# A change to a kernel

A Trainium2 kernel in raw Bass. Each change is traced through the code before it is run; then its result is given, and at the end why.

## The inputs

From the reference program:

~~~python
D_MODEL = 1024
BATCH = 1
SEQ = 512
DEPTH = 1
HEAD_DIM = 64
Q_BLOCK = 128
A_HEADS = 4
A_PATTERNS = ((128, 1), (512, 4), (2048, 16))
A_GROUPS = 3
A_WIDTH = A_HEADS * HEAD_DIM
B_HEADS = 4
B_WIDTH = B_HEADS * HEAD_DIM
IDX_HEADS = 4
IDX_DIM = 64
TOPK_MAX = 256
C_HEADS = 4
C_WIDTH = C_HEADS * HEAD_DIM
C_LORA_W = 32
C_LORA_A = 32
C_LORA_G = 64
C_LORA_V = 16
C_IN = 3 * C_WIDTH + C_LORA_W + C_LORA_A + C_LORA_G
C_GN_EPS = 64e-5
D_HEADS = 4
D_INNER = D_HEADS * HEAD_DIM
D_GROUPS = 2
D_STATE = 64
D_CONV = 4
D_CHUNK = 128
D_XBC = D_INNER + 2 * D_GROUPS * D_STATE
D_NORM_EPS = 1e-5
N_BRANCH = 4
BRANCH_WIDTH = 256
N_EXPERT_GROUPS = 4
EXPERTS_PER_GROUP = 8
N_EXPERTS = N_EXPERT_GROUPS * EXPERTS_PER_GROUP
TOP_K_EXPERTS = 2
D_EXPERT = 512
MOE_BLOCK = 128
LN_EPS = 1e-5
DEEPNORM_ALPHA = (2 * DEPTH) ** 0.25
DEEPNORM_BETA = (8 * DEPTH) ** -0.25
IN_WIDTH = sum(size for _, size in IN_SEGMENTS)
_first_inputs = first_inputs
_narrow_inputs = first_inputs
def setup_inputs(seed=0):
    out = dict(first_inputs(seed))
    for name, value in second_inputs(seed + 1).items():
        if name != "x":
            out[name + "_2"] = value
    return out
def setup_inputs(seed=0):
    import zlib
    import numpy as np
    out = dict(_drawn_inputs(seed))
    spreads = {}
    factors = {'ctx_2': 8.0,
     'c_ctx_2': 5.579,
     'b_ada_2': 8.0,
     'g_attn_2': 8.0,
     'w_in_2': 3.884,
     'g_qa_2': 8.0,
     'w_uq_2': 8.0,
     'g_kva_2': 8.0,
     'w_ukv_2': 6.491,
     'g_mla_q_2': 8.0,
     'g_mla_k_2': 8.0,
     'g_na_q_2': 8.0,
     'g_na_k_2': 8.0,
     'rpb_2': 8.0,
     'w_mla_o_2': 6.539,
     'w_na_o_2': 4.628,
     'w_out_2': 3.965,
     'g_mlp_2': 6.758}
    for name, (base, spread) in spreads.items():
        noise = np.random.default_rng([zlib.crc32(name.encode()), seed]).standard_normal(out[name].shape)
        drawn = base * np.exp(spread * noise) if base else spread * noise
        out[name] = jnp.asarray(drawn.astype(out[name].dtype))
    for name, factor in factors.items():
        out[name] = (out[name] * factor).astype(out[name].dtype)
    return out
~~~

## The kernel

This version passes the check below. Parts that the changes do not touch are left out, as marked.

~~~python
from contextlib import ExitStack
import concourse.bass as bass
from concourse import mybir
F32 = mybir.dt.float32
I32 = mybir.dt.int32
U32 = mybir.dt.uint32
ALU = mybir.AluOpType
ACT = mybir.ActivationFunctionType
AX = mybir.AxisListType.X
P = 128
BANK = 512
BANKS = 8
T = 512
TT = T // P
D = 1024
DK = D // P
HD = 64
RING = 4
DEEP = 5
TILE = DK * BANK
# ... lines 21 to 42 left out
        self.nc, self.A, self.out, self.groups = nc, A, out, 0
# ... lines 44 to 50 left out
    def __init__(self, pe, evac, on, tile=None, after=(), needs=(), other=None, pool="", reads=(), dma=False):
        self.dma = dma
        self.pe, self.evac, self.on, self.tile, self.other = pe, evac, on, tile, other
        self.after, self.needs, self.pool, self.reads = tuple(after), tuple(needs), pool, tuple(reads)
class Entry:
    def __init__(self, head, parts, n, turns, masks=None):
        self.head, self.parts, self.n, self.turns, self.masks = head, parts, n, turns, masks
class Quad:
    def __init__(self, steps, weigh, out, width):
        self.steps, self.weigh, self.out, self.width = steps, weigh, out, width
# ... lines 61 to 78 left out
        self.eng, self.sem, self.n = eng, sem, 0
# ... lines 80 to 83 left out
    def post(self, ins):
        self.n += 1
        ins.then_inc(self.sem, 1)
# ... lines 87 to 91 left out
        self.sig = Signals(self.nc, self.name)
        return self
    def sb(self, name, shape, dt=F32):
        return self.ctx.enter_context(self.nc.sbuf_tensor(f"{self.name}_{name}", shape, dt))
# ... lines 96 to 102 left out
        self.tiles, self.groups_done = tiles, groups_done
# ... lines 104 to 112 left out
        self.landed = [nc.alloc_semaphore(name=f"weights_landed{s}") for s in range(max(slots))]
        self.issued, self.taken = 0, 0
        self.last_group = {}
    def view(self, i):
        _, k, n = self.tiles[i]
        return self.bufs[self.slot[i]][:, 0:k * n].rearrange("p (k n) -> p k n", k=k)
# ... lines 119 to 135 left out
def group(pe, evac, on, tile=None, after=(), needs=(), other=None, pool="", reads=(), dma=False):
    return Group(pe, evac, on, tile, after, needs, other, pool, reads, dma)
# ... lines 138 to 146 left out
PAIRED_BANKS = {"scores": [(0, 2), (2, 2)], "": [(b, 1) for b in range(4, BANKS)]}
def products(M, name, groups, tiles=0, pools=ALL_BANKS, extra=None):
    nc, W = M.nc, M.weights
    sig, base = Signals(nc, name), M.groups
# ... lines 151 to 153 left out
    made = []
# ... lines 155 to 175 left out
        for on in "vsg":
# ... lines 177 to 234 left out
def move(eng, out, in_, scale=None):
    if on_scalar(eng):
        return eng.activation(out, in_, ACT.Copy, scale=1.0 if scale is None else scale)
    if scale is None:
        return eng.tensor_copy(out, in_)
    return eng.tensor_scalar(out, in_, scale, None, ALU.mult)
def matmuls(pe, out, pairs):
    for j, (lhsT, rhs) in enumerate(pairs):
        last = pe.matmul(out, lhsT, rhs, start=(j == 0), stop=(j == len(pairs) - 1))
    return last
def column_groups(M, tile, c0, width, xT, out, on="v", scale=None, rows=T, evac=None, needs=()):
# ... lines 246 to 250 left out
        def pe(pe_, bank, r0=r0, n=n):
            return matmuls(pe_, bank[0:width, 0:n],
                           [(w[:, j, c0:c0 + width], xT[:, j, r0:r0 + n]) for j in range(k)])
        def ev(eng, bank, link, r0=r0, n=n):
            if evac:
                return evac(eng, bank[0:width, 0:n], link, r0, n)
            return move(eng, out[:, r0:r0 + n], bank[0:width, 0:n], scale)
        groups.append(group(pe, ev, on, tile, needs=needs))
    return groups
def row_groups(M, tile, c0, width, xT, outs, on="vs", rows=T, evac=None, needs=()):
# ... lines 261 to 264 left out
        def pe(pe_, bank, t=t):
            return matmuls(pe_, bank[:, 0:width],
                           [(xT[:, j, t * P:(t + 1) * P], w[:, j, c0:c0 + width]) for j in range(k)])
        def ev(eng, bank, link, t=t):
            if evac:
                return evac(eng, bank[:, 0:width], link, t)
            return move(eng, outs(t), bank[:, 0:width])
        groups.append(group(pe, ev, on[t % len(on)], tile, needs=needs))
    return groups
def transposes(M, src, dst, rows, cols, on="vs", evac=None, needs=None):
    groups = []
    for j in range(cols):
        for t0 in range(0, rows, 4):
            n = min(4, rows - t0)
            def pe(pe_, bank, j=j, t0=t0, n=n):
                for t in range(n):
                    last = pe_.transpose(bank[:, t * P:(t + 1) * P], src(t0 + t, j), M.ident[:, :])
                return last
            def ev(eng, bank, link, j=j, t0=t0, n=n):
                if evac:
                    return evac(eng, bank[:, 0:n * P], link, j, t0, n)
                return move(eng, dst(j, t0, n), bank[:, 0:n * P])
# ... lines 287 to 289 left out
def attend(M, st, name, quads, heads, nk, chunks, bufs=None, pool="scores"):
    slots = 3
    S, PT = bufs or (st.sb(f"{name}_S", [P, slots, heads, nk]), st.sb(f"{name}_PT", [P, 2, 2, chunks, 2 * P]))
# ... lines 293 to 295 left out
    scale = st.sb(f"{name}_scale", [P, 4, heads])
    steps = [(q, x, entries) for q, quad in enumerate(quads) for x, entries in enumerate(quad.steps)]
    N = len(steps)
    masked = steps[0][2][0].masks is not None
    scored, maxed, exped, normed, turned, weighed = {}, {}, {}, {}, {}, {}
    def score(i):
        entries = steps[i][2]
        def pe(pe_, bank):
            for j in range(len(entries[0].parts)):
                for e, entry in enumerate(entries):
                    c0, q, k, n = entry.parts[j]
                    last = pe_.matmul(bank[:, e * BANK + c0:e * BANK + c0 + n], q, k, start=True, stop=True)
            return last
# ... lines 309 to 337 left out
        def ev(dve, _, link):
            link(dve.reciprocal(scale[:, i % 4, :], total[:, i % 4, :]))
            for e, entry in enumerate(steps[i][2]):
                s = S[:, i % slots, e, 0:entry.n]
                last = dve.tensor_scalar(s, s, scale[:, i % 4, e:e + 1], None, ALU.mult)
            return last
# ... lines 344 to 346 left out
        turned[i] = []
# ... lines 348 to 387 left out
    order = []
    for i in range(-2, N + 1):
        now = []
# ... lines 391 to 409 left out
    nc, sig = M.nc, st.sig
# ... lines 411 to 426 left out
            small = st.sb("small", [WIN, 3, 2 * WIN])
# ... lines 428 to 448 left out
    nc, sig = M.nc, st.sig
# ... lines 450 to 453 left out
    gs = transposes(M, lambda t, j: x_rows[:, t, j * P:(j + 1) * P],
                    lambda j, t0, n: M.xT[:, j, t0 * P:(t0 + n) * P], TT, DK)
    first = gs[0].pe
# ... lines 457 to 459 left out
    gs[0].pe = first_pe
# ... lines 461 to 475 left out
    t0 = M.weights.taken
    nq = A_G * A_W
    gs = []
    for lo in range(0, 2 * nq, P):
        g, x = (lo % nq) // A_W, (lo % nq) // P
        dst, scale = (qT, HD ** -0.5) if lo < nq else (kT, None)
        def ev(eng, bank, link, r0, n, g=g, x=x, dst=dst, scale=scale):
            out = dst[:, x, :]
            if g:
                c = 4 if g == 1 else 16
                out, bank = class_order(out, g), bank.rearrange("p (i c) -> p i c", c=c)
            return move(eng, out, bank, scale)
        gs += column_groups(M, t0 + 3 * (lo // BANK), lo % BANK, P, M.xT, None, "vs"[(lo // P) % 2], evac=ev)
# ... lines 489 to 503 left out
                eng, v[:, t, g * A_W:(g + 1) * A_W], bank[:, 0:A_W]), "vs"[t % 2], tile))
# ... lines 505 to 507 left out
    gs, done = [], []
    for pair in range(2):
        for g, tiles in ((0, (0, 1)), (0, (2, 3)), (1, range(TT)), (2, range(TT))):
# ... lines 511 to 549 left out
    work = st.sb("work", [P, TT, A_H])
# ... lines 551 to 554 left out
    gs, out, in_ = [], [[], []], []
# ... lines 556 to 567 left out
    def of(g, n):
        return stats[:, 0, :, :, n] if g == 0 else nat[:, g - 1, :, :, n]
# ... lines 570 to 600 left out
    PT = st.sb("PT", [P, 2, A_COLS])
    gs, weighed = [], []
    scales, turns = [], []
    for h in range(A_H):
        def scale(dve, _, link, h=h):
# ... lines 606 to 613 left out
    order = [0, 1, 2, 3, 4, 5, 6] + list(range(7, 15))
    for h in range(A_H):
        pair, side = h // 2, h % 2
        mine = []
        for a, b in ((0, 4), (4, 7), (7, 11), (11, 15)):
            def pe(pe_, bank, h=h, a=a, b=b):
                for x in range(a, b):
                    last = pe_.transpose(bank[:, (x - a) * P:(x - a + 1) * P],
                                         S[:, h, order[x] * P:(order[x] + 1) * P], M.ident[:, :])
                return last
# ... lines 624 to 629 left out
        def weigh(pe, bank, pair=pair):
# ... lines 631 to 647 left out
        weighed.append(group(weigh, lambda eng, bank, link, pair=pair: move(eng, oT[:, pair, :], bank), "v",
                             needs=turns[h - 1] + turns[h]))
# ... lines 650 to 652 left out
    t0 = M.weights.taken
    gs = []
    for c in range(4):
        gs += column_groups(M, t0, c * P, P, M.xT, (qT if c < 2 else kT)[:, c % 2, :], "vs"[c % 2],
                            HD ** -0.5 if c < 2 else None)
    gs += row_groups(M, t0 + 3, 0, B_W, M.xT, lambda t: v[:, t, :])
    for c in range(2):
        gs += column_groups(M, t0 + 3, B_W + c * P, P, M.xT, iqT[:, c, :], "vs"[c])
    w = M.weights.view(t0 + 6)
    def both(pe, bank):
        for j in range(DK):
            for half in (0, HD):
                last = pe.matmul(bank[half:half + HD, :], w[:, j, 0:HD], M.xT[:, j, :], start=j == 0, stop=j == DK - 1)
        return last
# ... lines 667 to 672 left out
    first = group(None, lambda dve, _, link: dve.tensor_copy(mask[:, 0, 0:P], M.causal[:, :]), "v")
# ... lines 674 to 678 left out
            def pe(pe_, bank, t=t, h=h, n=n):
                half = slice((h % 2) * HD, (h % 2 + 1) * HD)
                return pe_.matmul(bank[:, 0:n], iqT[half, h // 2, t * P:n], ikT[half, 0:n], start=True, stop=True)
# ... lines 682 to 689 left out
        def choose(dve, _, link, t=t, n=n):
# ... lines 691 to 703 left out
        qT, kT = qk[:, 0, :, :], qk[:, 1, :, :]
# ... lines 705 to 707 left out
        S = big[:, 0:A_H * A_COLS].rearrange("p (h n) -> p h n", h=A_H)
# ... lines 709 to 744 left out
        quads = []
        for pair in range(2):
# ... lines 747 to 764 left out
def row_bcast(dram, n):
    return bass.AP(dram.tensor, dram.offset, [[0, P], [1, n]])
def rwkv_masks(M, st, upper, upper_eq, level, reset, heads, pair):
    def masks(pool):
        link = Chain(pool, st.sig["masks"])
# ... lines 770 to 792 left out
    nc, A = M.nc, M.A
# ... lines 794 to 798 left out
        heads = sf.sb("heads", [P, P])
        pair = sf.sb("pair", [P, 2])
        reset = sf.sb("reset", [P, T])
        cols = sf.sb("cols", [P, 5, 2])
# ... lines 803 to 823 left out
    nc, A = M.nc, M.A
# ... lines 825 to 872 left out
                        def ev(eng, bank, link, dst=dst, par=par, t2=t2, mask=mask):
                            return eng.tensor_tensor(
                                dst[:, par, t2:t2 + 2, :, :].rearrange("p t h n -> p (t h) n"),
                                bank.rearrange("p (x n) -> p x n", n=P),
                                mask[:, :].unsqueeze(1).to_broadcast([P, 4, P]), ALU.mult)
# ... lines 878 to 892 left out
    nc, sig = M.nc, Signals(M.nc, "c_oper")
# ... lines 894 to 896 left out
    a, kk, tmp = steps[3], steps[4], steps[5]
# ... lines 898 to 948 left out
            dve.tensor_tensor(tmp[:, :, :], kk[:, :, :], kk[:, :, :], ALU.mult).then_inc(sig["squares"], 1)
# ... lines 950 to 982 left out
    nc, sig = M.nc, Signals(M.nc, "c_double")
# ... lines 984 to 1065 left out
    nc, sig = M.nc, Signals(M.nc, "c_scan")
# ... lines 1067 to 1158 left out
    nc, A, sig = M.nc, M.A, Signals(M.nc, "c_norm")
# ... lines 1160 to 1165 left out
    vh = v_rows[:, :, :].rearrange("p t (h n) -> p (t h) n", n=HD)
# ... lines 1167 to 1450 left out
            def ev(eng, bank, link):
                if n == 0:
                    return eng.tensor_tensor(merged[:, t, cols], s, bank, ALU.mult)
                link(eng.tensor_tensor(tmp[:, x, :], s, bank, ALU.mult))
                return eng.tensor_tensor(merged[:, t, cols], merged[:, t, cols], tmp[:, x, :], ALU.add)
# ... lines 1456 to 1479 left out
        def pe(pe_, bank, j=j):
            for i in range(2):
                for t in range(2):
                    last = pe_.transpose(bank[:, (2 * i + t) * P:(2 * i + t + 1) * P],
                                         src[:, 2 * r + t, (j + i) * P:(j + i + 1) * P], M.ident[:, :])
            return last
        def ev(eng, bank, link, j=j):
            both = bank.rearrange("p (k n) -> p k n", k=2)
            if evac is None:
                return move(eng, dst[:, j:j + 2, r * T // 2:(r + 1) * T // 2], both)
            link.post(evac(eng, dst[:, j, r * T // 2:(r + 1) * T // 2], both[:, 0, :], j))
            return evac(eng, dst[:, j + 1, r * T // 2:(r + 1) * T // 2], both[:, 1, :], j + 1)
        gs.append(group(pe, ev, on[len(gs) % len(on)], needs=needs, after=after))
    return gs
def row_quarters(xT):
    half = DK // 2
    return [xT[:, k * half:(k + 1) * half, r * T // 2:(r + 1) * T // 2] for r in range(2) for k in range(2)]
# ... lines 1497 to 1503 left out
def four_sums(buf):
    half, rows = DK // 2, T // 2
    return [buf[:, i * half * rows:(i + 1) * half * rows].rearrange("p (k n) -> p k n", k=half) for i in range(4)]
def two_sums(bufs):
    return [b.rearrange("p (k n) -> p k n", k=DK // 2) for b in bufs]
# ... lines 1509 to 1788 left out
NBLK = NE // 2 + SPARE
# ... lines 1790 to 1989 left out
def combine_groups(M, st, x, loaded):
# ... lines 1991 to 2003 left out
    def gains(sp):
        sp.dma_start(g[:, 0, :], row_bcast(A["ln2_g"][0], D)).then_inc(sig["ln2_in"], 16)
        sp.dma_start(g[:, 1, :], row_bcast(A["ln2_b"][0], D)).then_inc(sig["ln2_in"], 16)
# ... lines 2007 to 2034 left out
TC = CTX // P
TA = (T + CTX) // P
MH, QK, NOPE, ROPE = 8, 96, 64, 32
Q_LORA, KV_LORA = 768, 256
# ... lines 2039 to 2041 left out
NA_W = 512
DFF = 4 * D
GRID_W, ROWS = 64, 8
EPS = 1e-6
RPB_H, RPB_W = 15, 31
WIN = 16
RPB_RUN = (RPB_W + 16) * 8
LAYERS = 2
# ... lines 2050 to 2061 left out
        tiles += weight_tiles(A["w_ff1_2"][l], 0, DFF)
        for k in range(4):
            tiles += weight_tiles(A["w_ff2_2"][l, k * D:(k + 1) * D], 0, D)
    return tiles
# ... lines 2066 to 2072 stand in the diff
    sq, before = [b[:, 0:heads * d] for b in share.bufs], share.last
    ss = st.sb(f"{name}_ss", [P, tiles, heads])
# ... lines 2075 to 2081 stand in the diff
        return act.activation(rs[:, t, :], ss[:, t, :], ACT.Sqrt, bias=M.eps[:, :], scale=1.0 / d)
    def square(act, link, t):
        if load is not None:
            act.wait_ge(load(t), 16)
# ... lines 2086 to 2089 left out
    def scale(dve, link, t):
# ... lines 2091 to 2111 left out
    squares, sums, roots, scales, turns = [], [], [], [], []
    for t in range(tiles):
# ... lines 2114 to 2121 left out
        scales.append(group(None, lambda eng, _, link, t=t: scale(eng, link, t), "v",
                            after=((roots if heads > 1 else squares)[t],)))
        if rope is not None and t < TT:
            turns.append(group(None, lambda eng, _, link, t=t: turn(eng, link, t), "g",
# ... lines 2126 to 2135 stand in the diff
        if bias is None:
            return eng.activation(out, in_, ACT.Copy, scale=scale)
        return eng.activation(out, in_, ACT.Identity, scale=scale, bias=bias)
    if bias is None:
# ... lines 2140 to 2211 left out
def stream_norm(M, layers, x):
    nc, A = M.nc, M.A
    with Stage(nc, "norm_in") as st:
# ... lines 2215 to 2218 left out
        def load(sp):
            for t in range(TT):
                sp.dma_start(x_in[:, t, :], M.x1[t * P:(t + 1) * P, :]).then_inc(sig[f"x{t}"], 16)
            for l in range(LAYERS):
                sp.dma_start(g[:, 2 * l, :], A["g_attn_2"][l]).then_inc(sig["small"], 16)
                sp.dma_start(g[:, 2 * l + 1, :], A["g_mlp_2"][l]).then_inc(sig["small"], 16)
# ... lines 2225 to 2229 left out
        def gain(eng, link, l, n, out):
            if l == 0 and n == 0:
                eng.wait_ge(sig["small"], 16 * 2 * LAYERS)
# ... lines 2233 to 2239 left out
        with nc.Block() as block:
            @block.sync
            def _(sp):
                rows = M.x_lat.rearrange("(c t b) d -> b c t d", b=2, t=TT)
                for b in range(2):
                    sp.dma_start(rows[b], x_in[b * GRID_W:(b + 1) * GRID_W, 0:TT, :]).then_inc(sig["saved"], 16)
# ... lines 2246 to 2259 left out
    def ev(eng, bank, link, j, t0, n):
        dst = hT[:, j, t0 * P:(t0 + n) * P]
        if by_row:
            dst = dst.rearrange("p (c r) -> p r c", r=ROWS)
            bank = bank.rearrange("p (r c) -> p r c", r=ROWS)
        return scaled(eng, dst, bank, gain[:, j, s:s + 1], mod[:, shift + j, s:s + 1])
    return transposes(M, lambda t, j: x[:, t, j * P:(j + 1) * P], None, tiles, DK, evac=ev, needs=needs)
def head_transposes(M, x, dst, tiles, scale=None, made=None):
    gs = []
    for h in range(MH):
        for t0 in range(0, tiles, 4):
            n = min(4, tiles - t0)
            def pe(pe_, bank, h=h, t0=t0, n=n):
                for t in range(n):
                    last = pe_.transpose(bank[0:QK, t * P:(t + 1) * P], x[:, t0 + t, h * QK:(h + 1) * QK],
                                         M.ident[:, :])
                return last
            gs.append(group(pe, lambda eng, bank, link, h=h, t0=t0, n=n: move(
# ... lines 2278 to 2382 stand in the diff
    gs = []
    for x in range(MH // 2):
        def pe(pe_, bank, x=x):
            if x == 0:
# ... lines 2387 to 2400 left out
    def load(pool):
# ... lines 2402 to 2431 left out
def neighbourhood_attention(M, L, l, hT, yT, sums):
    nc, A = M.nc, M.A
    with Stage(nc, f"na{l}") as st:
# ... lines 2435 to 2440 left out
        with Stage(nc, f"na_in{l}") as si:
# ... lines 2442 to 2444 left out
            def masks(pool):
# ... lines 2446 to 2450 left out
                pool.sem_inc(si.sig["flip_made"], 1)
# ... lines 2452 to 2461 left out
            def landed(sp):
                sp.wait_ge(si.sig["context"], 32)
# ... lines 2464 to 2535 left out
    def ev(eng, bank, link, t, half):
        cols = slice(half * BANK, (half + 1) * BANK)
        link(eng.tensor_tensor(bank, bank, gt[:, cols], ALU.mult))
        return eng.tensor_tensor(x[:, t, cols], x[:, t, cols], bank, ALU.add)
# ... lines 2540 to 2543 left out
    def ev(eng, bank, link):
        if on_scalar(eng):
            link(eng.activation(dst, bank, ACT.Relu))
            return eng.activation(dst, dst, ACT.Square)
        link(eng.tensor_scalar(dst, bank, 0.0, None, ALU.max))
        return eng.tensor_tensor(dst, dst, dst, ALU.mult)
# ... lines 2550 to 2568 left out
def first_product(M, t0, hT, hidden, sums, top, rest, gate):
    W = M.weights
    half, rows, size = DK // 2, T // 2, TILE // 2
    pairs = DFF // BANK // 2
    S = [sums[:, i * size:(i + 1) * size].rearrange("p (k n) -> p k n", k=half) for i in range(2)]
# ... lines 2574 to 2577 left out
    def a(p):
        return [W.view(t0 + 2 * p + x)[:, k * half:(k + 1) * half, :] for x in range(2) for k in range(2)]
# ... lines 2580 to 2594 left out
        def ev(dve, _, link):
            if i == 1:
                W.arrived(dve, t0 + 2 * p)
                W.arrived(dve, t0 + 2 * p + 1)
            return left_sum(i, link, dve, S, *a(p))
# ... lines 2600 to 2615 left out
    for p in range(pairs):
# ... lines 2617 to 2660 left out
        if p + 1 < pairs:
            s2 = left(p + 1, 2, (p3[1],), (s1,))
# ... lines 2663 to 2668 left out
def second_product(M, t0, hidden, hT, gt, sums, x_rows, pieces, ended, gate):
    W = M.weights
    half, rows, size = DK // 2, T // 2, TILE // 2
    parts = DFF // D
    R = [sums[:, i * size:(i + 1) * size].rearrange("p (k n) -> p k n", k=half) for i in range(2)]
    S = [sums[:, (4 + i) * size // 2:(5 + i) * size // 2].rearrange("p (k n) -> p k n", k=half) for i in range(2)]
    free = [hT[:, k, :] for k in range(DK)] + [sums[:, 3 * size + i * BANK:3 * size + (i + 1) * BANK] for i in range(6)]
    order = ("1", "2", "5", "6", "7", "3", "4")
    V = {(n, x): free[2 * i + x] for i, n in enumerate(order) for x in range(2)}
    def a(k):
        return [hidden[:, DK * k + half * j:DK * k + half * (j + 1), r * rows:(r + 1) * rows]
                for r in range(2) for j in range(2)]
    def b(k):
        return [W.view(t0 + 2 * k + x)[:, half * j:half * (j + 1), :] for j in range(2) for x in range(2)]
    def product(k, x, left, right, ev, on, needs, after=()):
# ... lines 2684 to 2691 stand in the diff
                W.arrived(dve, t0 + 2 * k)
                W.arrived(dve, t0 + 2 * k + 1)
            return right_sum(i, link, dve, R, *b(k))
        return group(None, ev, "v", reads=reads, after=after)
    gs, before = [], {}
    s1, r1 = left(0, 1, (ended["5"],), pieces[0]), right(0, 1, (ended["7"],))
    s2, r2 = left(0, 2, (ended["6"],), (s1,)), right(0, 2, (ended["3"],), (r1,))
    early = [s1, s2, r1], [r2]
    for k in range(parts):
        a11, a12, a21, a22 = a(k)
        b11, b12, b21, b22 = b(k)
        ends, now = k == parts - 1, {}
# ... lines 2704 to 2716 left out
        def finish(dve, link, v, x, i, j):
            cols, out = slice(j * BANK, (j + 1) * BANK), x_rows[:, 2 * i + x, j * BANK:(j + 1) * BANK]
# ... lines 2719 to 2733 left out
        def c12(dve, link, x):
# ... lines 2735 to 2737 left out
        def both(n, left, right, needs, then=None, after=lambda x: ()):
            gs.extend(add(n, x, left, right, needs, then if ends else None, after(x) if ends else ())
                      for x in range(2))
        both("1", a11, b11, pieces[k])
        both("2", a12, b21, (), c11, lambda x: (now["1", x], *gate))
# ... lines 2743 to 2753 stand in the diff
        both("7", S[0], R[0], (s3, r3), c22)
        s1, r1 = left(k + 1, 1, (now["7", 1],)), right(k + 1, 1, (now["7", 1],))
        gs += [s1, r1]
        both("3", S[1], b22, (s4,), c12)
        s2 = left(k + 1, 2, (now["3", 1],), (s1,))
# ... lines 2759 to 2765 left out
def halves_normed(M, st, name, x, made, xn, sq):
    made = [tuple(m) for m in made]
    work, scales = [], []
# ... lines 2769 to 2774 left out
def layer_output(M, layers, l, hT, y):
    L, last, W = layers[l], l == LAYERS - 1, M.weights
    with Stage(M.nc, f"out{l}") as st:
        hidden = st.sb("hidden", [P, DFF // P, T])
        sums = st.sb("sums", [P, 9 * BANK * 2])
        gt = st.sb("gt", [P, D])
        flat = hidden[:, :, :].rearrange("p k n -> p (k n)")
        t0 = W.taken
        R = two_sums([flat[:, i * TILE // 2:(i + 1) * TILE // 2] for i in range(2)])
        sg = flat[:, TILE:2 * TILE].rearrange("p (x i n) -> p x i n", x=2, i=4)
        S = four_sums(flat[:, 2 * TILE:3 * TILE])
# ... lines 2786 to 2801 left out
        top, rest = (half_transposes(M, merged, hT, r, needs=complete[r]) for r in range(2))
        gs += blocks[1][0] + loaded[0:2] + sum(blocks[1][1:4], []) + top + blocks[1][4] + loaded[2:4]
        parts = sg
        def done(dve, link, part, t, half):
            cols = slice(half * BANK, (half + 1) * BANK)
# ... lines 2807 to 2809 left out
        out, ends, _ = seven(M, t0 + 6, t0 + 7, quarters, S, made, R, p1, lambda x_, i, j: parts[:, x_, 2 * i + j, :],
# ... lines 2811 to 2816 left out
        work, scaled_ = halves_normed(M, st, "rms", x, [(ends[t, 0], ends[t, 1]) for t in range(TT)], xn, squares)
        def evac(eng, dst, bank, j):
# ... lines 2819 to 2824 left out
        first, pieces, ended = first_product(M, t0 + 8, hT, hidden, sums, top2, rest2, gate2)
        early, second, ready, now = second_product(M, t0 + 16, hidden, hT, gt, sums, x, pieces, ended, gate2)
        gs += first[:-2] + early[0] + first[-2:] + early[1] + second
        def target(t):
            if last:
                return M.out[0].rearrange("(r u c) d -> u c r d", u=TT, c=WIN)[t]
            return stream_rows(M, t)
        stores = [group(None, lambda act, _, link, t=t: act.dma_start(target(t), x[:, t, :]), "s", after=ready[t],
# ... lines 2833 to 2840 stand in the diff
            old = (now["7", 0], now["7", 1])
            top, rest = (half_transposes(M, xn2, hT, r, needs=scaled_[r], after=old, evac=evac) for r in range(2))
            tail = [gs.index(now["7", 0]), gs.index(now["4", 0])]
            gs[tail[0]:] = (work[0][0] + gs[tail[0]:tail[0] + 1] + work[0][1] + gs[tail[0] + 1:] + top
# ... lines 2845 to 2863 left out
def deep_order():
    pairs, total = NE // 2, sum(CTX_COSTS)
    places = [2 * (pairs * sum(CTX_COSTS[:i]) // total) + 1 for i in range(len(CTX_COSTS))]
    order = []
# ... lines 2868 to 2871 left out
def context_sections(M, st, tile):
# ... lines 2873 to 2882 left out
    S = rows[:, 0:3 * CTX].rearrange("p (s h n) -> p s h n", s=3, h=1)
# ... lines 2884 to 2892 left out
    def load(sp):
        for t in range(TC):
            sp.dma_start(x[:, t, :], A["ctx_2"][0][t * P:(t + 1) * P, :]).then_inc(sig[f"x{t}"], 16)
        for i, (name, l) in enumerate((("g_attn_2", 0), ("g_mlp_2", 0), ("g_attn_2", 1))):
            sp.dma_start(g[:, i, :], A[name][l]).then_inc(sig["small"], 16)
        for i, (name, l) in enumerate((("g_mla_q_2", 0), ("g_mla_k_2", 0), ("g_mla_k_2", 1))):
            sp.dma_start(head_gain[:, i, :], row_bcast(A[name][l], QK)).then_inc(sig["small"], 16)
        sp.dma_start(low_gain[:, 0:6], A["g_qa_2"][0]).then_inc(sig["small"], 16)
        for l in range(2):
            sp.dma_start(low_gain[:, 6 + 2 * l:8 + 2 * l], A["g_kva_2"][l]).then_inc(sig["small"], 16)
        for i, (name, l) in enumerate((("g_na_q_2", 0), ("g_na_k_2", 0), ("g_na_k_2", 1))):
            for p0 in (0, HD):
                sp.dma_start(na_gain[p0:p0 + HD, i:i + 1], A[name][l].rearrange("n -> n ()")
                             ).then_inc(sig["small"], 16)
    def gains(dve, _, link):
        dve.wait_ge(sig["small"], 15 * 16)
# ... lines 2909 to 3035 left out
                def pe(pe_, bank, w=w, c=c):
                    for half in range(2):
                        last = matmuls(pe_, bank[:, half * CTX:(half + 1) * CTX],
                                       [(w[:, j, (c + half) * P:(c + half + 1) * P], hT[:, j, :]) for j in range(DK)])
                    return last
# ... lines 3041 to 3078 left out
def second_block(M):
    nc, A = M.nc, M.A
    with Stage(nc, "layers") as st:
# ... lines 3082 to 3086 left out
        with Stage(nc, "norm1") as sn:
            x = sn.sb("x", [P, TT, D])
            stream_norm(M, layers, x)
            products(M, "h1", modulated(M, layers[0].mod, TT, x, layers[0].gain1, 0, hT, by_row=True))
        y = st.sb("yT", [P, 2, 4, TT * P])
# ... lines 3092 to 3098 stand in the diff
    M = Machine(nc, A, out)
    with ExitStack() as ctx:
        def sb(name, shape, dt=F32):
            return ctx.enter_context(nc.sbuf_tensor(name, shape, dt))
# ... lines 3103 to 3109 left out
        turns = weight_tiles(A["w_ada_2"][0], 0, 6 * D) + weight_tiles(A["w_ada_2"][1], 0, 6 * D)
# ... lines 3111 to 3118 left out
        context = context_tiles(A)
# ... lines 3120 to 3129 left out
        for name, rows, n in (("ctx_k", QK, MH * CTX), ("ctx_v", P, TC * MH * HD), ("ctx_nk", P, 4 * CTX),
                              ("ctx_nv", P, TC * NA_W)):
            pair = [nc.dram_tensor(f"{name}{l}", [rows, n], F32).ap() for l in range(LAYERS)]
# ... lines 3133 to 3141 left out
        M.weights = Weights(nc, ring, tiles, slots, nc.alloc_semaphore(name="groups_done"))
# ... lines 3143 to 3146 left out
        M.y_slot = nc.dram_tensor("y_slot", [P * NBLK, D], F32).ap()
# ... lines 3148 to 3153 left out
        with Stage(nc, "mixers") as st:
# ... lines 3155 to 3165 left out
            with Stage(nc, "deep") as sd:
                W = M.weights
# ... lines 3168 to 3211 left out
~~~

## The check

Each version is built for the chip and then run in the instruction-level simulator with its race detector on. The run must end, and the outputs must be finite and agree with the reference within bounds. A version can fail by a data race, a semaphore race, a deadlock, NaN or inf, wrong values, a read of memory that it has not written, or a refusal by the build. The simulator fills memory that was never written with NaN and refuses most reads of bytes that still belong to an earlier tile.

## Change 1, to the kernel above

~~~diff
--- before.py
+++ after.py
@@ -2066,7 +2066,8 @@
 class Squares:
     def __init__(self, bufs):
         self.bufs, self.last = bufs, ()
-def rms_groups(M, st, name, x, tiles, heads, d, gain=None, rope=None, made=None, load=None, out=None, share=None):
+def rms_groups(M, st, name, x, tiles, heads, d, gain=None, rope=None, made=None, load=None, out=None, share=None,
+               rope_tmp=None, lags=(0, 1, 1, 2, 2), chunks=None):
     if share is None:
         own = st.sb(f"{name}_sq", [P, 2, heads * d])
         share = Squares([own[:, i, :] for i in range(2)])
@@ -2075,7 +2076,7 @@
     rs = st.sb(f"{name}_rs", [P, tiles, heads])
     out = x if out is None else out
     if rope is not None:
-        tmp = st.sb(f"{name}_tmp", [P, 4, heads, 8])
+        tmp = st.sb(f"{name}_tmp", [P, 4, heads, 8]) if rope_tmp is None else rope_tmp
     def heads_of(v):
         return v.rearrange("p (h n) -> p h n", n=d)
     def root(act, t):
@@ -2126,10 +2127,12 @@
                                after=(scales[t], *turns[-1:])))
     share.last = tuple((sums if heads > 1 else squares)[-2:])
     work = []
-    for t in range(tiles + 2):
-        for steps, lag in ((squares, 0), (sums, 1), (roots, 1), (scales, 2), (turns, 2)):
-            if 0 <= t - lag < len(steps):
-                work.append(steps[t - lag])
+    for t in range(tiles + lags[-1]):
+        now = [steps[t - lag] for steps, lag in zip((squares, sums, roots, scales, turns), lags)
+               if 0 <= t - lag < len(steps)]
+        work += now
+        if chunks is not None:
+            chunks.append(now)
     return work, turns + scales[len(turns):]
 def scaled(eng, out, in_, scale, bias=None):
     if on_scalar(eng):
@@ -2278,105 +2281,165 @@
                 eng, dst[:, h, t0 * P:(t0 + n) * P], bank[0:QK, 0:n * P], scale), "vs"[len(gs) % 2],
                 needs=made[t0:t0 + n] if made else ()))
     return gs
-def latent_attention(M, L, l, hT, yT, sums):
-    nc, A = M.nc, M.A
+def head_pairs(M, x, dst, r, scale=None, needs=()):
+    gs = []
+    for h in range(0, MH, 2):
+        def pe(pe_, bank, h=h):
+            for i in range(2):
+                for t in range(2):
+                    last = pe_.transpose(bank[0:QK, (2 * i + t) * P:(2 * i + t + 1) * P],
+                                         x[:, 2 * r + t, (h + i) * QK:(h + i + 1) * QK], M.ident[:, :])
+            return last
+        gs.append(group(pe, lambda eng, bank, link, h=h: move(
+            eng, dst[:, h:h + 2, 2 * r * P:2 * (r + 1) * P], bank[0:QK, :].rearrange("p (h n) -> p h n", h=2), scale),
+            "vs"[len(gs) % 2], needs=needs))
+    return gs
+def latent_attention(M, L, l, hT, y, sums):
+    nc, A, half = M.nc, M.A, TILE // 2
+    yT, work_rows = y[:, 0, :, :], y[:, 1, :, :].rearrange("p k n -> p (k n)")
     with Stage(nc, f"mla{l}") as st:
-        qT = st.sb("qT", [P, MH * T])
-        kT = st.sb("kT", [P, MH * TA * P])
+        qT_all = st.sb("qT", [P, MH * T])
+        kT_all = st.sb("kT", [P, MH * TA * P])
         v = st.sb("v", [P, TA, MH * HD])
-        R = two_sums([qT[:, i * TILE // 2:(i + 1) * TILE // 2] for i in range(2)])
+        heads = st.sb("heads", [P, TT * MH * QK + TT * D])
+        S_rows = st.sb("S", [P, 3, 1, TA * P])
+        rope = st.sb("rope", [P, 2, TT, 2, 8])
+        gains = st.sb("gains", [P, 2, QK])
+        g_col = st.sb("g_col", [P, 8])
+        k_r = st.sb("k_r", [P, TT, ROPE])
+        k = heads[:, 0:TT * MH * QK].rearrange("p (t n) -> p t n", t=TT)
+        low = heads[:, TT * MH * QK:].rearrange("p (t n) -> p t n", t=TT)
+        PT = heads[:, 0:8 * TA * P].rearrange("p (q h c n) -> p q h c n", q=2, h=2, c=TA)
+        q, ckv = low[:, :, 0:Q_LORA], low[:, :, Q_LORA:D]
+        squares = Squares([work_rows[:, i * Q_LORA:(i + 1) * Q_LORA] for i in range(2)])
+        tmp = [work_rows[:, 2 * Q_LORA + i * 256:2 * Q_LORA + (i + 1) * 256].rearrange("p (i h n) -> p i h n", i=4, h=MH)
+               for i in range(2)]
+        R = two_sums([qT_all[:, i * half:(i + 1) * half] for i in range(2)])
         p1 = [v[:, x, :] for x in range(2)]
-        ckvT = qT[:, 0:KV_LORA // P * T].rearrange("p (k n) -> p k n", k=KV_LORA // P)
-        cqT = kT[:, 0:Q_LORA // P * T].rearrange("p (k n) -> p k n", k=Q_LORA // P)
-        qT = qT[0:QK, :].rearrange("p (h n) -> p h n", h=MH)
-        kT = kT[0:QK, :].rearrange("p (h n) -> p h n", h=MH)
-        with Stage(nc, f"mla_in{l}") as si:
-            rope = si.sb("rope", [P, 2, TT, 2, 8])
-            gains = si.sb("gains", [P, 2, QK])
-            g_col = si.sb("g_col", [P, 8])
-            k_r = si.sb("k_r", [P, TT, ROPE])
-            low = si.sb("low", [P, TT, D])
-            q, ckv = low[:, :, 0:Q_LORA], low[:, :, Q_LORA:D]
-            k = si.sb("k", [P, TT, MH * QK])
-            t0 = M.weights.taken
-            def small(sp):
-                s = si.sig["small"]
-                for i, name in enumerate(("rope_cos", "rope_sin")):
-                    for t in range(TT):
-                        sp.dma_start(rope[:, i, t, :, :],
-                                     bass.AP(A[name].tensor, t * WIN * TT * ROPE // 2,
-                                             [[TT * ROPE // 2, WIN], [ROPE // 2, TT], [GRID_W * TT * ROPE // 2, 2],
-                                              [1, ROPE // 2]])).then_inc(s, 16)
-                sp.dma_start(gains[:, 0, :], row_bcast(A["g_mla_q_2"][l], QK)).then_inc(s, 16)
-                sp.dma_start(gains[:, 1, :], row_bcast(A["g_mla_k_2"][l], QK)).then_inc(s, 16)
-                sp.dma_start(g_col[:, 0:6], A["g_qa_2"][l]).then_inc(s, 16)
-                sp.dma_start(g_col[:, 6:8], A["g_kva_2"][l]).then_inc(s, 16)
-                sp.wait_ge(s, (4 + 2 * TT) * 16)
-            def context(sp):
-                s = si.sig["context"]
-                sp.dma_start(kT[:, :, T:T + CTX], M.ctx_k[l].rearrange("p (h n) -> p h n", h=MH)).then_inc(s, 16)
-                sp.dma_start(v[:, TT:TA, :], M.ctx_v[l].rearrange("p (t n) -> p t n", t=TC)).then_inc(s, 16)
-            def landed(sp):
-                sp.wait_ge(si.sig["context"], 32)
-            def low_columns(dst, col):
-                return lambda eng, bank, link, j, a, n: scaled(
-                    eng, dst[:, j, a * P:(a + n) * P], bank, g_col[:, col + j:col + j + 1])
-            a, S = row_quarters(hT), four_sums(sums)
-            made = row_sums(a, S)
-            parts, ends, _ = seven(M, t0, t0 + 1, a, S, made, R, p1,
-                                   lambda x, i, j: low[:, 2 * i + x, j * BANK:(j + 1) * BANK])
-            rest = row_groups(M, t0 + 2, 0, ROPE, hT, lambda t: k_r[:, t, :])
-            with Stage(nc, f"mla_kvn{l}") as sn:
-                work, _ = rms_groups(M, sn, "ckv", ckv, TT, 1, KV_LORA, made=[(ends[t, 1],) for t in range(TT)])
-                products(M, f"low{l}", made + sum(parts[:6], []) + spread(parts[6] + rest, work), tiles=3,
-                         extra={"sync": small})
-            turned = transposes(M, lambda t, j: ckv[:, t, j * P:(j + 1) * P], None, TT, 2,
-                                evac=low_columns(ckvT, 6))
-            gs = []
-            for half in range(2):
-                def ev(eng, bank, link, t, half=half):
-                    b = bank.rearrange("p (h x n) -> p h x n", h=4, n=HD)
-                    kh = k[:, t, half * 4 * QK:(half + 1) * 4 * QK].rearrange("p (h n) -> p h n", n=QK)
-                    vh = v[:, t, half * 4 * HD:(half + 1) * 4 * HD].rearrange("p (h n) -> p h n", n=HD)
-                    link(move(eng, kh[:, :, 0:NOPE], b[:, :, 0, :]))
-                    link(move(eng, kh[:, :, NOPE:QK], k_r[:, t, :].unsqueeze(1).to_broadcast([P, 4, ROPE])))
-                    return move(eng, vh, b[:, :, 1, :])
-                gs += row_groups(M, t0 + 3, half * BANK, BANK, ckvT, None, evac=ev, needs=turned)
-            with Stage(nc, f"mla_qn{l}") as sn:
-                work, _ = rms_groups(M, sn, "cq", q, TT, 1, Q_LORA)
-                products(M, f"kv{l}", turned + spread(gs, work), tiles=1)
-            turned = transposes(M, lambda t, j: q[:, t, j * P:(j + 1) * P], None, TT, 6,
-                                evac=low_columns(cqT, 0))
-            gs = []
-            for c, w in ((0, BANK), (BANK, 256)):
-                gs += row_groups(M, t0 + 4 + c // BANK, 0, w, cqT, lambda t, c=c, w=w: q[:, t, c:c + w],
-                                 needs=turned)
-            with Stage(nc, f"mla_kn{l}") as sn:
-                work, _ = rms_groups(M, sn, "k", k, TT, MH, QK, gains[:, 1, :], rope)
-                products(M, f"q{l}", turned + spread(gs, work), tiles=2)
-            with Stage(nc, f"mla_t{l}") as sn:
-                work, made = rms_groups(M, sn, "q", q, TT, MH, QK, gains[:, 0, :], rope)
-                products(M, f"heads{l}", spread(head_transposes(M, k, kT, TT), work)
-                         + head_transposes(M, q, qT, TT, QK ** -0.5, made),
-                         extra={"sync": context, "late": landed})
+        ckvT = qT_all[:, 0:KV_LORA // P * T].rearrange("p (k n) -> p k n", k=KV_LORA // P)
+        cqT = qT_all[:, KV_LORA // P * T:].rearrange("p (k n) -> p k n", k=Q_LORA // P)
+        qT = qT_all[0:QK, :].rearrange("p (h n) -> p h n", h=MH)
+        kT = kT_all[0:QK, :].rearrange("p (h n) -> p h n", h=MH)
+        t0 = M.weights.taken
+        small_landed = st.sig["small"]
+        def small(sp):
+            for i, name in enumerate(("rope_cos", "rope_sin")):
+                for t in range(TT):
+                    sp.dma_start(rope[:, i, t, :, :],
+                                 bass.AP(A[name].tensor, t * WIN * TT * ROPE // 2,
+                                         [[TT * ROPE // 2, WIN], [ROPE // 2, TT], [GRID_W * TT * ROPE // 2, 2],
+                                          [1, ROPE // 2]])).then_inc(small_landed, 16)
+            sp.dma_start(gains[:, 0, :], row_bcast(A["g_mla_q_2"][l], QK)).then_inc(small_landed, 16)
+            sp.dma_start(gains[:, 1, :], row_bcast(A["g_mla_k_2"][l], QK)).then_inc(small_landed, 16)
+            sp.dma_start(g_col[:, 0:6], A["g_qa_2"][l]).then_inc(small_landed, 16)
+            sp.dma_start(g_col[:, 6:8], A["g_kva_2"][l]).then_inc(small_landed, 16)
+        context = [group(None, lambda pool, _, link: pool.dma_start(
+                       kT[:, :, T:T + CTX], M.ctx_k[l].rearrange("p (h n) -> p h n", h=MH)), "g", dma=True),
+                   group(None, lambda pool, _, link: pool.dma_start(
+                       v[:, TT:TA, :], M.ctx_v[l].rearrange("p (t n) -> p t n", t=TC)), "g", dma=True)]
+        a, S = row_quarters(hT), four_sums(sums)
+        made = row_sums(a, S)
+        parts, ends, _ = seven(M, t0, t0 + 1, a, S, made, R, p1,
+                               lambda x, i, j: low[:, 2 * i + x, j * BANK:(j + 1) * BANK])
+        w_r, quarters, pick = M.weights.view(t0 + 2), v[:, 2, :], v[:, 3, 0:ROPE]
+        def rope_quarters(pe, bank):
+            for j in range(DK):
+                c = ROPE * (j % 4)
+                last = pe.matmul(bank[c:c + ROPE, :], w_r[:, j, :], hT[:, j, :], start=j < 4, stop=j >= 4)
+            return last
+        def rope_rows(pe, bank):
+            for t in range(TT):
+                last = pe.matmul(bank[:, t * ROPE:(t + 1) * ROPE], quarters[:, t * P:(t + 1) * P], pick,
+                                 start=True, stop=True)
+            return last
+        def stacked(dve, _, link):
+            dve.wait_ge(small_landed, (4 + 2 * TT) * 16)
+            return dve.tensor_reduce(pick, M.ident[:, :].rearrange("p (q n) -> p n q", q=4), AX, ALU.add)
+        picked = group(None, stacked, "v")
+        summed = group(rope_quarters, lambda act, bank, link: move(act, quarters, bank), "s", t0 + 2)
+        rope_done = group(rope_rows, lambda act, bank, link: move(
+            act, k_r[:, :, :], bank[:, 0:TT * ROPE].rearrange("p (t n) -> p t n", t=TT)), "s",
+            needs=(summed, picked))
+        ckv_chunks, cq_chunks, k_chunks, q_chunks = [], [], [], []
+        for r in range(2):
+            rows = slice(2 * r, 2 * r + 2)
+            for name, x, n, chunks, of in (("ckv", ckv, KV_LORA, ckv_chunks, lambda t: (ends[t, 1],)),
+                                           ("cq", q, Q_LORA, cq_chunks, lambda t: (ends[t, 0], ends[t, 1]))):
+                chunks.append(rms_groups(M, st, f"{name}{r}", x[:, rows, :], 2, 1, n, share=squares,
+                                         made=[of(2 * r + t) for t in range(2)]))
+        gs = context + made + sum(parts[:4], []) + [picked, summed] + parts[5] + ckv_chunks[0][0]
+        gs += parts[4][0:1] + cq_chunks[0][0] + parts[4][1:] + ckv_chunks[1][0] + parts[6] + [rope_done]
+        def low_columns(dst, col):
+            return lambda eng, bank, link, j, a, n: scaled(
+                eng, dst[:, j, a * P:(a + n) * P], bank, g_col[:, col + j:col + j + 1])
+        def latent_pair(r):
+            def pe(pe_, bank):
+                for j in range(2):
+                    for t in range(2):
+                        last = pe_.transpose(bank[:, (2 * j + t) * P:(2 * j + t + 1) * P],
+                                             ckv[:, 2 * r + t, j * P:(j + 1) * P], M.ident[:, :])
+                return last
+            def ev(eng, bank, link):
+                for j in range(2):
+                    last = scaled(eng, ckvT[:, j, 2 * r * P:2 * (r + 1) * P], bank[:, 2 * j * P:2 * (j + 1) * P],
+                                  g_col[:, 6 + j:7 + j])
+                    if j == 0:
+                        link.post(last)
+                return last
+            return group(pe, ev, "s", needs=ckv_chunks[r][1])
+        turned = [latent_pair(r) for r in range(2)]
+        ups = []
+        for x in range(2):
+            def ev(eng, bank, link, t, x=x):
+                b = bank.rearrange("p (h x n) -> p h x n", h=4, n=HD)
+                kh = k[:, t, x * 4 * QK:(x + 1) * 4 * QK].rearrange("p (h n) -> p h n", n=QK)
+                vh = v[:, t, x * 4 * HD:(x + 1) * 4 * HD].rearrange("p (h n) -> p h n", n=HD)
+                link.post(move(eng, kh[:, :, 0:NOPE], b[:, :, 0, :]))
+                link.post(move(eng, kh[:, :, NOPE:QK], k_r[:, t, :].unsqueeze(1).to_broadcast([P, 4, ROPE])))
+                eng.wait_ge(link.sem, link.n)
+                return move(eng, vh, b[:, :, 1, :])
+            ups.append(row_groups(M, t0 + 3, x * BANK, BANK, ckvT, None, on="sv"[x], evac=ev, needs=()))
+        for x in range(2):
+            for t in range(TT):
+                ups[x][t].needs = (turned[t // 2], rope_done)
+                ups[x][t].after += (rope_done,)
+        k_work, k_made = rms_groups(M, st, "k", k, TT, MH, QK, gains[:, 1, :], rope, made=list(zip(*ups)), share=squares,
+                                    rope_tmp=tmp[0], chunks=k_chunks)
+        up = [[ups[0][t], ups[1][t]] for t in range(TT)]
+        gs += turned[0:1] + up[0] + turned[1:2] + up[1] + cq_chunks[1][0] + up[2] + k_chunks[0] + up[3] + k_chunks[1]
+        low_turned = transposes(M, lambda t, j: q[:, t, j * P:(j + 1) * P], None, TT, 6, evac=low_columns(cqT, 0),
+                                needs=[(g,) for c in cq_chunks for g in c[1]])
+        uq = [row_groups(M, t0 + 4 + i, 0, w, cqT, lambda t, c=c, w=w: q[:, t, c:c + w], on="sv"[i], needs=low_turned)
+              for i, (c, w) in enumerate(((0, BANK), (BANK, 256)))]
+        q_work, q_made = rms_groups(M, st, "q", q, TT, MH, QK, gains[:, 0, :], rope, made=list(zip(*uq)), share=squares,
+                                    rope_tmp=tmp[1], lags=(0, 0, 0, 0, 0), chunks=q_chunks)
+        gs += low_turned[0:3] + k_chunks[2] + low_turned[3:6] + k_chunks[3]
+        k_turned = head_transposes(M, k, kT, TT, made=k_made)
+        gs += [uq[0][0], uq[1][0]] + k_chunks[4] + k_chunks[5] + q_chunks[0]
+        gs += [uq[0][1], uq[1][1]] + q_chunks[1] + [uq[0][2], uq[1][2]] + q_chunks[2] + k_turned
+        gs += [uq[0][3], uq[1][3]]
+        q_turned = [head_pairs(M, q, qT, r, QK ** -0.5, tuple(q_made[2 * r:2 * r + 2])) for r in range(2)]
+        gs += q_turned[0] + q_chunks[3]
         quads = []
-        for pair in range(MH // 2):
-            for t0 in range(0, TT, 2):
+        for first in range(0, TT, 2):
+            for pair in range(MH // 2):
                 n = TA * P
                 steps = []
-                for t in (t0, t0 + 1):
+                for t in (first, first + 1):
                     for h in (2 * pair, 2 * pair + 1):
                         q_t = qT[:, h, t * P:(t + 1) * P]
-                        parts = [(c, q_t, kT[:, h, c:min(c + BANK, n)], min(BANK, n - c))
-                                 for c in range(0, n, BANK)]
-                        steps.append([Entry(h, parts, n, [(x * P, P, 0, x) for x in range(TA)])])
-                        steps[-1][0].half = t - t0
+                        cols = [(c, q_t, kT[:, h, c:min(c + BANK, n)], min(BANK, n - c)) for c in range(0, n, BANK)]
+                        steps.append([Entry(h, cols, n, [(x * P, P, 0, x) for x in range(TA)])])
+                        steps[-1][0].half = t - first
                 weigh = [(side, v[:, x, (2 * pair + side) * HD:(2 * pair + side + 1) * HD], x, 0, P, 0, 2 * P)
                          for x in range(TA) for side in range(2)]
-                quads.append(Quad(steps, weigh, lambda eng, bank, link, pair=pair, t0=t0: move(
-                    eng, yT[:, pair, t0 * P:(t0 + 2) * P], bank), 2 * P))
-        with Stage(nc, f"mla_att{l}") as sa:
-            products(M, f"mla_p{l}", sum(attend(M, sa, f"mla{l}", quads, 1, T + CTX, TA), []), pools=PAIRED_BANKS)
+                quads.append(Quad(steps, weigh, lambda eng, bank, link, pair=pair, first=first: move(
+                    eng, yT[:, pair, first * P:(first + 2) * P], bank), 2 * P))
+        order = attend(M, st, f"mla{l}", quads, 1, T + CTX, TA, (S_rows, PT))
+        order[0][0].needs += tuple(context + k_turned + q_turned[0])
+        order[MH * 2][0].needs += tuple(q_turned[1])
+        gs += sum(order[:5], []) + q_turned[1] + sum(order[5:], [])
+        products(M, f"mla{l}", gs, tiles=6, extra={"sync": small}, pools=PAIRED_BANKS)
 def bias_groups(M, st, l, table, flip, flip_made):
     rev = st.sb("rev", [P, MH // 2, 2, 2 * P])
     arrived = [st.sig[f"bias_in{x}"] for x in range(MH // 2)]
@@ -2684,8 +2747,12 @@
         return group(lambda pe, bank: matmuls(pe, bank, [(left[:, j, x * P:(x + 1) * P], right[:, j, :])
                                                          for j in range(half)]),
                      ev, on, t0 + 2 * k + 1, other=t0 + 2 * k, needs=needs, after=after)
+    spare = hidden[:, 0:2, :].rearrange("p k n -> p (k n)").rearrange("p (k n) -> p k n", k=half)
     def left(k, i, reads, after=()):
         return group(None, lambda dve, _, link: left_sum(i, link, dve, S, *a(k)), "v", reads=reads, after=after)
+    def last_left(after):
+        a11, a12, a21, a22 = a(parts - 1)
+        return group(None, lambda dve, _, link: dve.tensor_tensor(spare, a12, S[1], ALU.subtract), "v", after=after)
     def right(k, i, reads, after=()):
         def ev(dve, _, link):
             if i == 1:
@@ -2743,11 +2810,17 @@
         both("5", S[0], R[0], (s1, r1))
         s3, r3 = left(k, 3, (now["5", 1],), (s2,)), right(k, 3, (now["5", 1],), (r2,))
         gs += [s3, r3]
+        if ends:
+            s4 = last_left((s2,))
+            gs.append(s4)
         both("6", S[1], R[1], (s2, r2), u2, lambda x: (now["1", x], now["5", x], before["3", x]))
-        s4, r4 = left(k, 4, (now["6", 1],)), right(k, 4, (now["6", 1],))
-        gs += [s4, r4]
+        if not ends:
+            s4 = left(k, 4, (now["6", 1],))
+            gs.append(s4)
+        r4 = right(k, 4, (now["6", 1],))
+        gs.append(r4)
         if ends:
-            both("3", S[1], b22, (s4,), c12, lambda x: (now["6", x],))
+            both("3", spare, b22, (s4,), c12, lambda x: (now["6", x],))
             both("7", S[0], R[0], (s3, r3), c22, lambda x: (now["6", x], before["4", x]))
             both("4", a22, R[1], (r4,), c21, lambda x: (now["7", x],))
             break
@@ -2833,8 +2906,8 @@
                         dma=True) for t in range(TT)]
         if not last:
             nxt = layers[l + 1]
-            xn2 = flat[:, 0:TILE].rearrange("p (t d) -> p t d", d=D)
-            squares = Squares([flat[:, TILE + i * D:TILE + (i + 1) * D] for i in range(2)])
+            xn2 = flat[:, 2 * BANK:2 * BANK + TILE].rearrange("p (t d) -> p t d", d=D)
+            squares = Squares([flat[:, 2 * BANK + TILE + i * D:2 * BANK + TILE + (i + 1) * D] for i in range(2)])
             work, scaled_ = halves_normed(M, st, "next", x, ready, xn2, squares)
             def evac(eng, dst, bank, j):
                 return scaled(eng, dst, bank, nxt.gain1[:, j, 0:1], nxt.mod[:, j, 0:1])
@@ -3092,7 +3165,7 @@
         for l, L in enumerate(layers):
             with Stage(nc, f"mix{l}") as sm:
                 rows = sm.sb("rows", [P, TILE])
-                latent_attention(M, L, l, hT, y[:, 0, :, :], rows)
+                latent_attention(M, L, l, hT, y, rows)
                 neighbourhood_attention(M, L, l, hT, y[:, 1, :, :], rows)
             layer_output(M, layers, l, hT, y)
 def program(nc, A, out):
~~~

### Trace

1. Hunks in diff order.
   - `rms_groups`: new `rope_tmp`, `lags` and `chunks` arguments. It can hand back per-trip lists.
   - New `head_pairs`: two heads × two row tiles per bank.
   - `latent_attention`: one stage and one `products` call on `PAIRED_BANKS`. Scratch moves into `y[:, 1]` and `heads`, `cqT` moves to `qT_all`, context DMAs become "g" groups, the rope product goes through `quarters` and `pick`, and quads run by `first`.
   - `second_product`: `spare` in `hidden[:, 0:2, :]` and `last_left`. The last S4 goes to `spare`, before product 6.
   - `layer_output`: `xn2` and its squares move up by 1024 columns.
   - The caller passes all of `y`.

2. `rms_groups` loop. Default lags give `range(tiles + 2)`, so k with 4 tiles has chunks 0..5, and `k_chunks[0]` to `[5]` are all emitted. With `lags=(0,0,0,0,0)` q has 4 chunks, 0..3, all emitted. Trip 0 of q holds square, sum, root, scale, turn of t=0 in dependency order. Nothing is dropped, and no "v" or "s" queue receives a step ahead of its producer.

3. Scratch sizes. `work_rows` has 4*512 = 2048 columns. The squares take 2*768 = 1536 and the tmps 2*256 = 512, total 2048. Each tmp is 4*8*8 = 256. Creation order is ckv0, cq0, ckv1, cq1, k, q, and the emission order is the same, so the `share.last` chain never points to a later group. y half 1 is otherwise first used by `neighbourhood_attention`, which runs afterwards.

4. `qT_all` has 4096 columns. R covers 0:2048 and 2048:4096, `ckvT` 0:1024, `cqT` 1024:4096. Does `latent_pair(0)` overwrite R while a product reads it? Its transpose follows `parts[6]` on PE, and its evacuation waits for that transpose. The Trainium skill states that MATMULs complete in program order, so the R reads are over. The final `qT` writes come from `head_pairs`, which PE issues after `uq[0][3], uq[1][3]`, the last `cqT` readers. Closed.

5. The rope product. For j=0..3 the output partitions 0, 32, 64, 96 start with `start=j < 4`; j=4..7 accumulate in the same quadrants. By the Trainium skill's PSUM page a `first_mm` clears only the quadrants written, so the four groups coexist. `pick[p, n]` sums ident[p, q*32+n] over q, giving 1 where p%32 == n. `rope_rows` then adds the four partial sums per column: [128, 32] per t, four disjoint column runs, each a single complete matmul. Values are right. `quarters` = `v[:, 2]` and `pick` = `v[:, 3, 0:32]` are both written before `rope_done` through `needs=(summed, picked)`.

6. Who overwrites v? `ups[x][t].after += (rope_done,)` protects rows 2 and 3. Rows 0 and 1 are `p1`. Can the scalar evacuation of `ups[0][0]` write `v[:, 0]` while an evacuation of `seven` still reads `p1`? `seven` is left out. The default pool has four single banks, and the groups after `parts[6]`'s two are `rope_done`, `turned[0]`, `ups[0][0]`. `ups[0][0]` is thus four places after `parts[6][0]`, and one row-1 group is four or more after `parts[6][1]`. With banks handed out in rotation, PE must see those evacuations finished before refilling the bank, and the scalar write follows PE. The rotation closes this as far as it is visible.

7. Is `small` landed for every reader? Twelve DMAs give 192, and `stacked` waits `(4 + 8) * 16` = 192 on vector. Scalar reads `g_col` in `latent_pair` after `ckv_chunks[r][1]`, vector groups queued behind `picked`. GpSimd's `turn` follows a vector scale. All inherit the wait.

8. Context DMAs write kT columns 512:768 and v rows from `TT`. Nothing else touches these now that `cqT` has left kT. `order[0][0].needs` carries both groups, so the first score waits for them. `dma=True` already exists for stores; its semaphore code is left out.

9. Ups evacuation: two posts, then `eng.wait_ge(link.sem, link.n)`, then the last move, so both kh writes are done before the group signals. `latent_pair` posts its first write and returns the second on the same scalar queue. The skill describes that queue as strict FIFO, which alone is not a visibility fence. `half_transposes` has the same form and signalling, with its first `evac` posted and no wait, and its consumers wait for the group; the chain implementation is left out. No fault is shown here.

10. PT over `heads`, with TA = 6 if CTX = 256. Quad parity 0 covers 0:3072, all of k. Parity 1 covers 3072:6144, rows 0..2 of `low`. `k_turned` precedes attention on PE, so k is free. Row 2 is still needed by `q_turned[1]`, emitted after `order[:5]`, i = -2..2. Scores there reach step 4 at most, and parity 1 is first written by the turning of step 4, which follows its score and softmax, hence after `q_turned[1]` on PE. Row 3 starts at 3072 + 3072 = 6144, past PT. Closed.

11. Quad order. first=0 gives 4 pairs × 4 steps = 16 steps, reading qT columns 0:256, ready by `q_turned[0]`. Step 16 is scored at i=14, which is `order[16]` = `order[MH * 2]`, with `needs` on `q_turned[1]`. Output columns are `first * P:(first + 2) * P`, 256 wide. The indices agree.

12. `head_pairs`: bank columns (2i+t)*128 become [QK, 2, 256], and the destination heads h:h+2, columns 2r*128 to 2(r+1)*128, match.

13. Swapping `parts[5]` ahead of `parts[4]`. The consumers fit products 3 and 7: `ckv_chunks[0]` after the first, `ckv_chunks[1]` after the second. `second_product` already takes 3 before 7 on its last block, but `seven`'s own `after` lists are left out. Possible, not shown.

14. `spare`: 2*512 = 1024 = 4*256 columns, the same shape as S[1]. It is written at k=3 from `a12 - S[1]` after `s2`. `s2` for k=3 waited on `now["3", 1]` of k=2, so PE has finished with block 0 of hidden. S[1] still holds S2 for product 6, and product 3 reads `spare` with `needs` on `s4`. `xn2` is now 1024:5120 and the squares 5120:7168, clear of `spare` and inside blocks 0 and 1, which are both finished.

15. Space. Stage columns are 4096 + 6144 + 3072 + 7168 + 2304 + 128 + 384 + 8 + 128 = 23432, plus small statistics. Before, the peak was near 13312 + 7816 + 1792 + 64 = 22984. Growth is about 2 to 3 KiB. With rows, hT, y and a four-tile ring the total is near 52300 of about 53248 columns, plus unseen residents, so it is tight and cannot be completed.

16. No printed line shows a fault. The riskiest access is PT's second half over q row 2, closed by `sum(order[:5], []) + q_turned[1]`. Remaining doubts are the space total, the swapped parts and the p1 reuse, all resting on left-out lines. A pass is forecast.

Verdict before the run: it passes the check (chance of passing: 75 in 100).

### Result

The version passed the check. It also gave the right result on a Trainium2 chip.

## Why change 1 passed

A near version deadlocked:

~~~text
DeadlockException: Deadlock detected!
simulate(): machine quiescent with 32 timeline(s) still parked — deadlock:
  core 0 I-11947: parked on SemWait { wait: SyncWait { sync_type: semaphore, id: 100, ant_name: Some("groups_done"), wait_mode: sem_ge_imm, wait_value: Some(718), wait_reg: None }, receive_overhead_ns: 0 }
  core 0 I-12064: parked on SemWait { wait: SyncWait { sync_type: semaphore, id: 136, ant_name: Some("mla0_moved_v"), wait_mode: sem_ge_imm, wait_value: Some(21), wait_reg: None }, receive_overhead_ns: 29 }
[cut]
~~~

From that version to this one:

~~~diff
--- before.py
+++ after.py
@@ -2362,11 +2362,10 @@
             needs=(summed, picked))
         ckv_chunks, cq_chunks, k_chunks, q_chunks = [], [], [], []
-        for name, x, n, chunks, of in (("ckv", ckv, KV_LORA, ckv_chunks, lambda t: (ends[t, 1],)),
-                                       ("cq", q, Q_LORA, cq_chunks, lambda t: (ends[t, 0], ends[t, 1]))):
-            for r in range(2):
-                rows = slice(2 * r, 2 * r + 2)
-                work, scaled_ = rms_groups(M, st, f"{name}{r}", x[:, rows, :], 2, 1, n, share=squares,
-                                           made=[of(2 * r + t) for t in range(2)])
-                chunks.append((work, scaled_))
+        for r in range(2):
+            rows = slice(2 * r, 2 * r + 2)
+            for name, x, n, chunks, of in (("ckv", ckv, KV_LORA, ckv_chunks, lambda t: (ends[t, 1],)),
+                                           ("cq", q, Q_LORA, cq_chunks, lambda t: (ends[t, 0], ends[t, 1]))):
+                chunks.append(rms_groups(M, st, f"{name}{r}", x[:, rows, :], 2, 1, n, share=squares,
+                                         made=[of(2 * r + t) for t in range(2)]))
         gs = context + made + sum(parts[:4], []) + [picked, summed] + parts[5] + ckv_chunks[0][0]
         gs += parts[4][0:1] + cq_chunks[0][0] + parts[4][1:] + ckv_chunks[1][0] + parts[6] + [rope_done]
~~~

The easiest place to break was the shared squares buffers. Each `rms_groups` call takes `share.last` into `before` and then replaces it with its own last groups. Because `heads` is 1 for ckv and cq, those are their `squares`. Call order therefore fixes who waits for whom, while `gs` fixes queue order.

`gs` emits `ckv_chunks[0][0]`, `cq_chunks[0][0]`, `ckv_chunks[1][0]`, then `cq_chunks[1][0]`. `for r in range(2):` outside the name loop creates them in the same order, so each wait points backwards.

The near version looped over names first: ckv0, ckv1, cq0, cq1. The squares of cq0 then depended on those of ckv1, which `gs` places later. `square(act, ...)` puts both on ScalarE, whose queue the Trainium skill calls strict FIFO. The wait at the head therefore blocks the increment it needs.

The diff changes only this nesting and the matching append. The message shows waits parked on `groups_done` at 718 and `mla0_moved_v` at 21. It does not name the pair; these are likely other engines stalled downstream. The rule comes from the code, supported by that queue order. The line that uses `before` is left out.

The trace in hindsight. The forecast was right. Step 3 decided it: it compared creation with emission order and closed the `share.last` chain.

Step 15 is false: "128 + 384 + 8 + 128" should have 192 for `gains` (2*96), so the sum is 23240, not "23432". The earlier peak "13312 + 7816 + 1792 + 64" should use 7624, giving 22792, not "near 22984". Growth of 2 to 3 KiB still holds.

Step 16 ranked the PT access as riskiest; the near run shows it was the chain. Steps 6, 9, 13 and 15 leaned on left-out lines. The pass settles that the build fits and that the swapped parts and `p1` reuse pass the check; the chip gave the right result.

To carry over. When several calls share scratch through a last-user chain, as with `share.last`, compare the order in which the calls are made with the order in which their groups are queued. A dependency on a group later in the same in-order queue deadlocks.
